# A change to a kernel

A Trainium2 kernel in Tile for eight cores. Each change is traced through the code before it is run; then its result is given, and at the end why.

## The inputs

From the reference program:

~~~python
D_MODEL = 1024
BATCH = 1
SEQ = 1024
DEPTH = 2
CHUNK = 64
Q_BLOCK = 128
N_MIXERS = 2
BRANCH_WIDTH = D_MODEL
IN_WIDTH = 4 * BRANCH_WIDTH
SB_HEADS = 16
SB_HEAD_DIM = BRANCH_WIDTH // SB_HEADS
DIFF_HEADS = 8
DIFF_HEAD_DIM = BRANCH_WIDTH // (2 * DIFF_HEADS)
N_DIFF_LAYERS = DEPTH // N_MIXERS
ALIBI_MAX_EXP = 8.0
RMS_EPS = 1e-6
NEG_INF = -1e30
kernel_name = "hybrid_stickbreak_diffattn_adaln_trunk"
_drawn_inputs = setup_float32
def setup_float32(seed: int = 0) -> dict:
    key = jax.random.key(0)
    ks = jax.random.split(key, 12)
    d = D_MODEL
    f = jnp.float32
    x = jax.random.normal(ks[0], (BATCH, SEQ, d), f)
    c = jax.random.normal(ks[1], (BATCH, d), f)
    w_ada = jax.random.normal(ks[2], (DEPTH, d, 3 * d), f) * (0.5 * d ** -0.5)
    b_ada = jax.random.normal(ks[3], (DEPTH, 3 * d), f) * 0.01
    g_pre = 1.0 + 0.1 * jax.random.normal(ks[4], (DEPTH, d), f)
    g_post = 1.0 + 0.1 * jax.random.normal(ks[5], (DEPTH, d), f)
    w_in = jax.random.normal(ks[6], (DEPTH, d, IN_WIDTH), f) * d ** -0.5
    w_out = jax.random.normal(ks[7], (DEPTH, BRANCH_WIDTH, d), f) * BRANCH_WIDTH ** -0.5
    diff_lambda = 0.1 * jax.random.normal(ks[8], (N_DIFF_LAYERS, 4, DIFF_HEAD_DIM), f)
    diff_subln = 1.0 + 0.1 * jax.random.normal(ks[9], (N_DIFF_LAYERS, 2 * DIFF_HEAD_DIM), f)
    return {"x": x, "c": c, "w_ada": w_ada, "b_ada": b_ada, "g_pre": g_pre, "g_post": g_post,
            "w_in": w_in, "w_out": w_out, "diff_lambda": diff_lambda, "diff_subln": diff_subln}
def setup_float32(seed=0):
    import zlib
    import numpy as np
    out = dict(_drawn_inputs(seed))
    spreads = {}
    factors = {'b_ada': 3.234}
    for name, (base, spread) in spreads.items():
        noise = np.random.default_rng([zlib.crc32(name.encode()), seed]).standard_normal(out[name].shape)
        drawn = base * np.exp(spread * noise) if base else spread * noise
        out[name] = __import__('jax').numpy.asarray(drawn.astype(out[name].dtype))
    for name, factor in factors.items():
        out[name] = (out[name] * factor).astype(out[name].dtype)
    return out
def setup_inputs():
    return {k: jnp.asarray(v).astype(jnp.bfloat16) for k, v in setup_float32(0).items()}
~~~

## The kernel

This version passes the check below. Parts that the changes do not touch are left out, as marked.

~~~python
import math
import ml_dtypes
import numpy as np
import concourse.bass as bass
import concourse.tile as tile
from concourse import mybir
ALL = ("core_a", "core_b", "hbm")
AF = mybir.ActivationFunctionType
OP = mybir.AluOpType
BF = mybir.dt.bfloat16
FH = mybir.dt.float16
# ... lines 12 to 17 stand in the diff
        "w_ada": (None, None, ALL),
        "b_ada": (None, ALL),
    }
def _constants(nc):
    eye = np.eye(128, dtype=np.float32)
    r = np.arange(128)
    strict = np.where(r[:, None] >= r[None, :], -1e30, 0.0).astype(np.float32)
    cb = np.concatenate([eye, strict, np.ones((128, 128), np.float32)], axis=1).astype(ml_dtypes.bfloat16)
    later = np.where(r[:, None] >= r[None, :], -8.0, 0.0)
    ch = np.concatenate([later, np.full((128, 128), -8.0)], axis=1).astype(np.float16)
    pair = (r[:, None] % 32 == r[None, :] % 32).astype(np.float32)
    cf = np.concatenate([eye, pair], axis=1)
    m = np.arange(1024)
    dist = np.abs(m[None, :] - 896 - r[:, None]).astype(np.float64)
    hidden = (m[None, :] >= 960) & (r[:, None] < 64)
    tab = np.stack([np.where(hidden, -1e30, -8.0 * 2.0 ** -(h + 1) * dist) for h in range(8)])
    tab = tab.reshape(1024, 1024).astype(np.float32)
    return (
        nc.inline_tensor(cb, "const_bf"),
        nc.inline_tensor(ch, "const_fh"),
        nc.inline_tensor(cf, "const_f32"),
        nc.inline_tensor(tab, "const_alibi"),
    )
def weave(a, b, na=1, nb=1):
    a, b = iter(a), iter(b)
    live = [True, True]
    while any(live):
        for t, (g, n) in enumerate(((a, na), (b, nb))):
            for _ in range(n):
                if live[t]:
                    try:
                        next(g)
                    except StopIteration:
                        live[t] = False
        yield
def chain(*gens):
    for g in gens:
        yield from g
def run(g):
    for _ in g:
        pass
def idle(n):
    for _ in range(n):
        yield
def kernel(tc, ins, outs):
    nc = tc.nc
    eng = mybir.EngineType
    from contextlib import ExitStack
    with ExitStack() as es:
        pools = (
            es.enter_context(tc.tile_pool(name="one", bufs=1)),
            es.enter_context(tc.tile_pool(name="wk", bufs=2)),
            es.enter_context(tc.tile_pool(name="wk3", bufs=5)),
            es.enter_context(tc.tile_pool(name="big", bufs=2, space=bass.MemoryType.PSUM)),
            es.enter_context(tc.tile_pool(name="sm", bufs=4, space=bass.MemoryType.PSUM)),
# ... lines 73 to 75 left out
def _body(tc, nc, ins, outs, one, wk, wk3, big_p, sm_p):
# ... lines 77 to 83 left out
    def big(dt=F32, shape=(128, 2, 512)):
        return big_p.tile(list(shape), dt, tag="big", name="big")
    def sm(shape, dt=F32):
        return sm_p.tile(list(shape), dt, tag="sm", name="sm")
    SYNC = mybir.DependencyInfo(mybir.DependencyClass.Sync, mybir.DependencyReason.DATA)
    def after(ins_, dep):
        tc.add_manual_dep(ins_.ins, dep.ins.name, SYNC, reason="keep bulk loads behind the exchange")
# ... lines 91 to 95 left out
    nc.scalar.dma_start(out=bada[:], in_=ins["b_ada"][:, :].unsqueeze(0))
# ... lines 97 to 103 left out
    ld(
        out=xo[:],
        in_=x[0].rearrange("(q r f) c -> q r f c", q=4, r=8)[:, bass.ds(pid, 1), :, :].rearrange("q r f c -> (q r) f c"),
# ... lines 107 to 112 left out
    ident_t = one.tile([128, 128], BF, name="ident")
    nc.gpsimd.memset(ident_t[:], 1.0)
    nc.gpsimd.affine_select(
# ... lines 116 to 118 left out
        compare_op=OP.is_equal,
# ... lines 120 to 124 left out
    def load_win(l, m):
        return ld(
            out=win[l][:, :, m, :],
            in_=w_in[l, :, bass.ds(pid * 128 + m * 1024, 128)].rearrange("(k p) c -> p k c", p=128),
# ... lines 129 to 133 left out
    alibi = one.tile([128, 1024], F32, name="alibi")
# ... lines 135 to 139 left out
    ident, strict, ones = ident_t[:], cbf[:, 128:256], cbf[:, 256:384]
    later8, ones8 = cfh[:, 0:128], cfh[:, 128:256]
    ident_f, pair_f = cf32[:, 0:128], cf32[:, 128:256]
    eps = one.tile([128, 1], F32, name="eps")
    nc.gpsimd.memset(eps[:], EPS)
    one_bf = one.tile([1, 1], BF, name="one_bf")
    nc.gpsimd.memset(one_bf[:], 1.0)
    def sigmoid_to(dst, src, tmp):
        nc.scalar.activation(out=tmp, in_=src, func=AF.Exp, scale=-1.0)
        nc.vector.tensor_scalar(tmp, tmp, 1.0, 1e30, OP.add, OP.min)
        nc.vector.reciprocal(dst, tmp)
    ce = one.tile([128, 8], F32, name="ce")
    sigmoid_to(ce[:], c_sb[:], ce[:])
    cond = one.tile([128, 8], BF, name="cond")
    after(win_k, nc.vector.tensor_tensor(cond[:], ce[:], c_sb[:], OP.mult))
    gv = one.tile([128, 32], F32, name="gv")
    svec, shvec, gate = [None, None], [None, None], [None, None]
    def ada(l):
        acc = [sm([128, 1])[:] for _ in range(3)]
        for k in range(8):
            for t in range(3):
                nc.tensor.matmul(
                    acc[t], wada[l][:, k, t * 128 : (t + 1) * 128], cond[:, k : k + 1], start=k == 0, stop=False
                )
            if k == 3:
                yield
        for t in range(3):
            nc.tensor.matmul(acc[t], bada[0:1, l, t * 128 : (t + 1) * 128], one_bf[:], start=False, stop=True)
        mine = one.tile([128, 3], F32, name=f"adamine{l}")
        for t in range(3):
            ada.evac = nc.vector.tensor_copy(mine[:, t : t + 1], acc[t])
        ac = one.tile([128, 8, 3], F32, name=f"adac{l}")
        with tc.collective(replica_groups=GROUPS, shared_outs=[ac[:]], sems=1) as cc:
            inc = cc.remote_dma_broadcast_einops(ac[:], mine[:], remote_sem=cc.sems[0], repeat="R p t -> S p R t")
            cc.wait_inc(cc.sems[0], inc, acquire=[ac[:]])
        ada_all[l] = ac[:].rearrange("p r t -> p (r t)")
        yield
        if l:
            scale_vec(l)
    ada_all = [None, None]
    def scale_vec(l):
        flat = ada_all[l]
        s = one.tile([128, 8], F32, name=f"s{l}")
        nc.vector.scalar_tensor_tensor(s[:], flat[:, 8:16], 1.0, gv[:, l * 8 : l * 8 + 8], OP.add, OP.mult)
        svec[l], shvec[l] = s, flat[:, 0:8]
# ... lines 185 to 200 stand in the diff
        return inc
    def gather_rows(dst, src):
        with tc.collective(replica_groups=GROUPS, shared_outs=[dst], sems=1) as cc:
            inc = send_rows(cc, cc.sems[0], dst, src)
            cc.wait_inc(cc.sems[0], inc, acquire=[dst])
    xoT = one.tile([128, 8, 128], F32, name="xoT")
    junk0 = wk.tile([128, 1024], BF, tag="th", name="junk")
    ss0 = one.tile([128, 1], F32, name="ss0")
    rs0 = one.tile([128, 1], F32, name="rs0")
    nc.scalar.activation(out=junk0[:], in_=xo[:], func=AF.Square, accum_out=ss0[:])
    rstd_to(rs0[:], ss0[:], 1.0 / 1024)
    xn = one.tile([128, 1024], BF, name="xn")
    nc.vector.tensor_scalar(xn[:], xo[:], rs0[:], None, OP.mult)
    g = ada(0)
    next(g)
    next(g)
    pt = sm([128, 8, 128], BF)
    for k in range(8):
        nc.tensor.transpose(pt[:, k, :], xn[:, k * 128 : (k + 1) * 128], ident)
    pgv = sm([128, 32], BF)
    nc.tensor.transpose(pgv[:], vec[:], ident[0:32, 0:32])
    nc.vector.tensor_copy(gv[:], pgv[:])
    scale_vec(0)
    ptr = sm([128, 8, 128], BF)
    for k in range(8):
        nc.tensor.transpose(ptr[:, k, :], xo[:, k * 128 : (k + 1) * 128], ident)
    after(load_win(0, 0), ada.evac)
    hs0 = [one.tile([128, 8, 64], BF, name=f"hs0{h}") for h in range(2)]
    tm = wk.tile([128, 8, 64], F32, name="t")
    nc.vector.tensor_tensor(tm[:], pt[:, :, 0:64], per_ch(svec[0][:]), OP.mult)
    mod = nc.vector.tensor_tensor(hs0[0][:], tm[:], per_ch(shvec[0]), OP.add)
    for k in range(8):
        nc.scalar.activation(
            out=hs0[1][:, k, :],
            in_=pt[:, k, 64:128],
            func=AF.Identity,
            scale=svec[0][:, k : k + 1],
            bias=shvec[0][:, k : k + 1],
        )
    with tc.collective(replica_groups=GROUPS, shared_outs=hT[0], sems=2) as cc:
        incs = [send_rows(cc, cc.sems[h], hT[0][h], hs0[h][:]) for h in range(2)]
        for h in range(2):
            cc.wait_inc(cc.sems[h], incs[h], acquire=[hT[0][h]])
    after(load_win(0, 3), mod)
    load_win(0, 2)
    ld(out=cfh[:], in_=cfh_d[:, :])
    with tc.issue_after(mod.ins):
        nc.vector.tensor_copy(xoT[:], ptr[:])
    run(g)
    qT = [one.tile([128, 1024], BF, name=f"qT{l}") for l in range(2)]
    kT = [one.tile([128, 1024], BF, name=f"kT{l}") for l in range(2)]
    vv = [one.tile([128, 8, 128], BF, name=f"vv{l}") for l in range(2)]
    gz0 = [one.tile([128, 512], F32, name=f"gz0{h}") for h in range(2)]
    zboth = one.tile([128, 2, 512], F32, name="zc", tag="z")
    zc = [zboth[:, h] for h in range(2)]
    def bulk_loads():
        wada[1] = one.tile([128, 8, 384], BF, tag="wada", name="wada1")
        src1 = ins["w_ada"][1].rearrange("(p k) c -> p k c", k=8)
        after(ld(out=wada[1][:], in_=src1), inproj_qk.first)
        ld(out=wout[0][:], in_=w_out[0].rearrange("(k p) c -> p k c", p=128))
        for m in range(4):
            load_win(1, m)
        ld(out=cf32[:], in_=cf32_d[:, :])
        ld(out=alibi[:], in_=alibi_d[bass.ds(pid * 128, 128), :])
# ... lines 265 to 273 stand in the diff
                if k % 2 == 1:
                    yield
            if m == 1:
                nc.scalar.copy(kT[l][:, cols], ps[:])
            else:
                nc.vector.tensor_copy(qT[l][:, cols], ps[:])
    inproj_qk.first = None
    def inproj0_vz(h):
        ps = sm([128, 512])
        for k in range(8):
            nc.tensor.matmul(ps[:], win[0][:, k, 3, :], hT[0][h][:, k, :, :, :], start=k == 0, stop=k == 7)
            if k % 2 == 1:
                yield
        nc.scalar.activation(out=gz0[h][:], in_=ps[:], func=AF.Softplus, scale=-1.0)
        nc.vector.tensor_copy(zc[h], ps[:])
        ps = sm([128, 4, 128])
        for i in range(4):
            for k in range(8):
                nc.tensor.matmul(
                    ps[:, i, :], hT[0][h][:, k, i // 2, 4 * (i % 2) : 4 * (i % 2) + 4, :], win[0][:, k, 2, :], start=k == 0, stop=k == 7
                )
            yield
        nc.vector.tensor_copy(vv[0][:, 4 * h : 4 * h + 4, :], ps[:])
    def gates0(h):
        nc.scalar.activation(out=gz0[h][:], in_=gz0[h][:], func=AF.Exp, scale=-1.0)
        nc.gpsimd.tensor_tensor(gz0[h][:], gz0[h][:], zc[h], OP.mult)
    class Stick:
        def __init__(self, h):
            self.h, self.q0, self.nj = h, 512 * h, 4 * (h + 1)
            self.off = [max(0, 128 * j - self.q0) for j in range(self.nj)] + [512]
            sp = one.tile([128, self.nj, 2, 512], FH, name=f"sp{h}", tag="spb" if h else "hf10")
            st = [one.tile([128, 2, 512], FH, name=f"st{h}{j}") for j in range(2)]
            if h:
                sh = one.tile([128, 4, 2, 512], FH, name="st1", tag="hf11")
                st += [sh[:, j] for j in range(4)]
            self.sp, self.st = [sp[:, j] for j in range(self.nj)], st
            self.after = [None] * self.nj
        def logits(self, ps, j, stop):
            off, q0 = self.off, self.q0
            diag = 128 * j >= q0
            for hd in range(2):
                pr = slice(hd * 64, hd * 64 + 64)
                nc.tensor.matmul(
                    ps[:, hd, off[j] : 512],
                    kT[0][pr, j * 128 : (j + 1) * 128],
                    qT[0][pr, q0 + off[j] : q0 + 512],
                    start=True,
                    stop=stop and not diag,
                )
            if diag:
                for hd in range(2):
                    nc.tensor.matmul(ps[:, hd, off[j] : off[j] + 128], ident, strict, start=False, stop=stop)
        def spread(self):
            off, sp, st, after, nj = self.off, self.sp, self.st, self.after, self.nj
            for j in reversed(range(nj)):
                ps = big()
                self.logits(ps, j, True)
                nc.scalar.activation(
                    out=sp[j][:, :, off[j] :], in_=ps[:, :, off[j] :], func=AF.Softplus, scale=0.125
                )
                if j == nj - 2:
                    after[j] = sp[j + 1]
                elif j < nj - 2:
                    a, b = off[j + 1], off[j + 2]
                    if b > a:
                        nc.vector.tensor_copy(st[j][:, :, a:b], sp[j + 1][:, :, a:b])
# ... lines 340 to 381 stand in the diff
        with tc.collective(replica_groups=GROUPS, shared_outs=[yr[:]], sems=1) as cc:
            inc = 0
            for q in range(n):
                inc += cc.remote_dma_broadcast_einops(
                    yr[:, :, q * 32 : q * 32 + 32],
                    y[:, q * 256 : q * 256 + 256],
                    remote_sem=cc.sems[0],
                    rearrange="R p (S f) -> S p R f",
# ... lines 390 to 398 stand in the diff
                    ps[:, n, :], wout[0][:, k, n * 128 : (n + 1) * 128], yr[:, k, :], start=k == 0, stop=k == 7
                )
# ... lines 401 to 435 stand in the diff
        nc.vector.tensor_scalar(gsub[:], gsub_c[:], 1.0 - LAM_INIT, None, OP.mult)
        d = one.tile([128, 2], F32, name="lamd")
        pr = one.tile([128, 2, 64], F32, name="lampr")
        for i in range(2):
            nc.vector.tensor_tensor_reduce(
                pr[:, i, :], lamv[:, 2 * i, :], lamv[:, 2 * i + 1, :], 1.0, 0.0, OP.mult, OP.add, d[:, i : i + 1]
            )
# ... lines 443 to 473 stand in the diff
            self.i, self.W = i, 128 * (i + 1)
        def probs(self):
            i, W = self.i, self.W
            if W <= 512:
                b = big()
                lp = [b[:, 0, :], b[:, 1, :]]
            else:
                lp = [big(shape=(128, 1024))[:] for _ in range(2)]
            for a in range(0, W, 512):
                for n in range(2):
                    pr = slice(n * 64, n * 64 + 64)
                    nc.tensor.matmul(
                        lp[n][:, a : min(a + 512, W)],
                        qT[1][pr, i * 128 : (i + 1) * 128],
                        kT[1][pr, a : min(a + 512, W)],
# ... lines 489 to 517 stand in the diff
            for a in range(0, i + 1, 4):
                b = min(a + 4, i + 1)
                wp = sm([128, 4, 128])
                for k in range(a, b):
                    for n in range(2):
# ... lines 523 to 529 stand in the diff
                if a:
                    nc.vector.tensor_copy(self.wt[:, a:b, :], wp[:, 0 : b - a, :])
                else:
                    nc.scalar.copy(self.wt[:, a:b, :], wp[:, 0 : b - a, :])
        def values(self):
            i = self.i
            po = sm([128, 128])
            for k in range(i + 1):
                nc.tensor.matmul(po[:], self.wt[:, k, :], vv[1][:, k, :], start=k == 0, stop=k == i)
# ... lines 539 to 545 stand in the diff
            i = self.i
            pt = sm([128, 128], BF)
            nc.tensor.transpose(pt[:], self.yy[:], ident)
            nc.vector.tensor_scalar(
                y1[i // 2][:, (i % 2) * 128 : (i % 2 + 1) * 128], pt[:], gsub[:], None, OP.mult
            )
    def diff(tiles):
        n = len(tiles)
        ds = [Diff(i) for i in tiles]
        for s in range(n + 3):
            if s < n:
                ds[s].probs()
                yield
            if 0 <= s - 3 < n:
                ds[s - 3].turn()
            if 0 <= s - 2 < n:
                ds[s - 2].values()
                yield
            if 0 <= s - 1 < n:
                ds[s - 1].combine()
                yield
    ggrow = one.tile([128, 256], F32, name="ggrow")
    x1r = [one.tile([128, 256], BF, name=f"x1r{t}") for t in range(4)]
    def final_prep():
        gb = one.tile([128, 8, 32], BF, name="gb")
        nc.vector.tensor_copy(gb[:], gate[1][:].unsqueeze(2).broadcast_to([128, 8, 32]))
        pg = sm([128, 256])
        for n in range(8):
            p0 = (n // 2) * 32
            nc.tensor.matmul(
                pg[p0 : p0 + 32, (n % 2) * 128 : (n % 2 + 1) * 128],
                gb[:, n, :],
                ident,
                start=True,
                stop=True,
# ... lines 581 to 590 stand in the diff
                nc.tensor.transpose(
                    pt[p0 : p0 + 32, (n % 2) * 128 : (n % 2 + 1) * 128],
                    xb[:, n, q * 32 : q * 32 + 32],
# ... lines 594 to 600 stand in the diff
            for cg in range(4):
                nc.tensor.matmul(
                    ps[cg * 32 : cg * 32 + 32, :],
                    yr[:, k, :],
                    wout[1][:, k, cg * 256 : (cg + 1) * 256],
                    start=k == 0,
                    stop=k == 7,
                    tile_position=(0, cg * 32),
                )
        yield
        junk = wk.tile([128, 256], BF, name="junk2")
        ss = wk.tile([128, 1], F32, name="ss2")
        nc.scalar.activation(out=junk[:], in_=ps, func=AF.Square, accum_out=ss[:])
        tt = wk.tile([128, 256], F32, tag="t", name="t2")
        nc.vector.tensor_tensor(tt[:], ps, ggrow[:], OP.mult)
        yield
        pss = sm([128, 1])
        nc.tensor.matmul(pss[:], pair_f, ss[:], start=True, stop=True)
        rs = wk.tile([128, 1], F32, name="rs2")
        rstd_to(rs[:], pss[:], 1.0 / 1024)
# ... lines 621 to 627 stand in the diff
            )
            cc.wait_inc(cc.sems[0], inc, acquire=[fa[:]])
        for cg in range(4):
            nc.sync.dma_start(
                out=out[0, t * 256 : (t + 1) * 256, cg * 256 : (cg + 1) * 256].rearrange("(R r) c -> r R c", r=32),
                in_=fa[cg * 32 : cg * 32 + 32, :, :],
            )
    A, B = Stick(0), Stick(1)
    run(inproj_qk(0, 0))
    bulk_loads()
    run(inproj0_vz(0))
    run(weave(A.spread(), inproj_qk(0, 1), 1, 2))
    run(weave(chain(idle(2), B.spread()), inproj0_vz(1)))
# ... lines 641 to 730 stand in the diff
~~~

## The check

Each version is built for the chip and then run in the instruction-level simulator with its race detector on. The run must end, and the outputs must be finite and agree with the reference within bounds. A version can fail by a data race, a semaphore race, a deadlock, NaN or inf, wrong values, a read of memory that it has not written, or a refusal by the build. The simulator fills memory that was never written with NaN and refuses most reads of bytes that still belong to an earlier tile. Tile gives a tile its slot at its first write; tiles of one tag take their slots in the order in which the code first writes them, while other ready work may be reordered; a deadlock over slots is found when the kernel is built.

## Change 1, to the kernel above

~~~diff
--- before.py
+++ after.py
@@ -12,6 +12,7 @@
 F32 = mybir.dt.float32
 GROUPS = [list(range(8))]
 EPS = 1e-6
+PIECES = ((0, 2), (2, 1), (3, 1))
 LAM_INIT = 0.8 - 0.6 * math.exp(-0.3)
 def input_shard_spec():
     return {
@@ -185,16 +186,16 @@
         g = one.tile([128, 8], F32, name=f"gg{l}")
         nc.vector.tensor_tensor(g[:], flat[:, 16:24], gv[:, 16 + l * 8 : 24 + l * 8], OP.mult)
         gate[l] = g
-    def rstd_to(dst, src, scale):
-        nc.scalar.activation(out=dst, in_=src, func=AF.Ln, scale=scale, bias=eps[:])
+    def rstd_to(dst, src, scale, e=None):
+        nc.scalar.activation(out=dst, in_=src, func=AF.Ln, scale=scale, bias=(e or eps)[:])
         nc.scalar.activation(out=dst, in_=dst, func=AF.Exp, scale=-0.5)
     def per_ch(v):
         return v.unsqueeze(2).broadcast_to([128, 8, 64])
     h0 = one.tile([128, 2, 8, 2, 8, 32], BF, name="h0T", tag="hw")
-    hT = [[h0[:, h] for h in range(2)], [None, None]]
+    hT = [[h0[:, h] for h in range(2)], [None] * 3]
     def send_rows(cc, sem, dst, src):
         inc = 0
-        for q in range(2):
+        for q in range(dst.shape[2]):
             inc += cc.remote_dma_broadcast_einops(
                 dst[:, :, q, :, :], src[:, :, q * 32 : q * 32 + 32], remote_sem=sem, repeat="R p c f -> S p c R f"
             )
@@ -265,9 +266,10 @@
         ld(out=lamv[:], in_=ins["diff_lambda"][0].partition_broadcast(128))
         ld(out=gsub_c[:], in_=ins["diff_subln"][0].unsqueeze(1))
     def inproj_qk(l, h):
-        cols = slice(h * 512, (h + 1) * 512)
+        r0, n = (PIECES[h][0] * 256, PIECES[h][1] * 256) if l else (h * 512, 512)
+        cols = slice(r0, r0 + n)
         for m in (1, 0):
-            ps = sm([128, 512])
+            ps = sm([128, n])
             for k in range(8):
                 mm = nc.tensor.matmul(ps[:], win[l][:, k, m, :], hT[l][h][:, k, :, :, :], start=k == 0, stop=k == 7)
                 inproj_qk.first = inproj_qk.first or mm
@@ -340,42 +342,76 @@
                     nc.vector.tensor_tensor(st[j][:, :, b:], sp[j + 1][:, :, b:], after[j + 1][:, :, b:], OP.add)
                     after[j] = st[j]
                 yield
-        def weights(self, j):
-            off, last = self.off, j == self.nj - 1
-            ps = big()
-            self.logits(ps, j, False)
-            for hd in range(2):
-                nc.tensor.matmul(ps[:, hd, off[j] :], later8, self.sp[j][:, hd, off[j] :], start=False, stop=last)
-            if not last:
-                for hd in range(2):
-                    nc.tensor.matmul(
-                        ps[:, hd, off[j + 1] :], ones8, self.after[j][:, hd, off[j + 1] :], start=False, stop=True
+        def attend(self, pc, ahead=1):
+            qa, nq = PIECES[pc]
+            lo, n = qa * 256 - self.q0, nq * 256
+            hi, per = lo + n, 512 // n
+            off = [max(o, lo) for o in self.off]
+            nj = sum(o < hi for o in off)
+            pv = sm([128, n])
+            def weights(js):
+                ps = big(shape=(128, per, 2, n))
+                for i, j in enumerate(js):
+                    for hd in range(2):
+                        pr = slice(hd * 64, hd * 64 + 64)
+                        nc.tensor.matmul(
+                            ps[:, i, hd, off[j] - lo :],
+                            kT[0][pr, j * 128 : (j + 1) * 128],
+                            qT[0][pr, self.q0 + off[j] : self.q0 + hi],
+                            start=True,
+                            stop=False,
+                        )
+                w = wk3.tile([128, per, 2, n], BF, tag="e", name="w")
+                for i, j in enumerate(js):
+                    a, last = off[j] - lo, j == nj - 1
+                    for hd in range(2):
+                        if 128 * j >= self.q0 + lo:
+                            nc.tensor.matmul(ps[:, i, hd, a : a + 128], ident, strict, start=False, stop=False)
+                    for hd in range(2):
+                        nc.tensor.matmul(
+                            ps[:, i, hd, a:], later8, self.sp[j][:, hd, off[j] : hi], start=False, stop=last
+                        )
+                    if not last:
+                        for hd in range(2):
+                            nc.tensor.matmul(
+                                ps[:, i, hd, off[j + 1] - lo :],
+                                ones8,
+                                self.after[j][:, hd, off[j + 1] : hi],
+                                start=False,
+                                stop=True,
+                            )
+                groups = [js] if all(off[j] == lo for j in js) else [[j] for j in js]
+                for gr in groups:
+                    i0, i1, a = gr[0] - js[0], gr[-1] - js[0] + 1, off[gr[0]] - lo
+                    nc.scalar.activation(
+                        out=w[:, i0:i1, :, a:], in_=ps[:, i0:i1, :, a:], func=AF.Exp, scale=0.125
                     )
-            w = wk3.tile([128, 2, 512], BF, tag="e", name="w")
-            nc.scalar.activation(out=w[:, :, off[j] :], in_=ps[:, :, off[j] :], func=AF.Exp, scale=0.125)
-            return w
-        def values(self, pv, j, w):
-            for hd in range(2):
-                nc.tensor.matmul(
-                    pv[hd * 64 : hd * 64 + 64, self.off[j] :],
-                    vv[0][:, j, hd * 64 : hd * 64 + 64],
-                    w[:, hd, self.off[j] :],
-                    start=j == 0,
-                    stop=j == self.nj - 1,
-                )
-        def attend(self, ahead):
-            pv = sm([128, 512])
-            ws = []
-            for j in range(self.nj):
-                ws.append(self.weights(j))
-                if j >= ahead:
-                    self.values(pv, j - ahead, ws[j - ahead])
-                yield
-            for j in range(self.nj - ahead, self.nj):
-                self.values(pv, j, ws[j])
-                yield
-            self.y = one.tile([128, 512], BF, name=f"y0{self.h}")
-            nc.vector.tensor_tensor(self.y[:], pv[:], gz0[self.h][:], OP.mult)
+                return w
+            def values(js, w):
+                for i, j in enumerate(js):
+                    a = off[j] - lo
+                    for hd in range(2):
+                        nc.tensor.matmul(
+                            pv[hd * 64 : hd * 64 + 64, a:],
+                            vv[0][:, j, hd * 64 : hd * 64 + 64],
+                            w[:, i, hd, a:],
+                            start=j == 0,
+                            stop=j == nj - 1,
+                        )
+            todo = []
+            for j0 in range(0, nj, per):
+                js = list(range(j0, min(j0 + per, nj)))
+                todo.append((js, weights(js)))
+                if len(todo) > ahead:
+                    values(*todo.pop(0))
+                yield
+            while todo:
+                values(*todo.pop(0))
+                yield
+            y = one.tile([128, n], BF, name=f"y0{pc}")
+            nc.vector.tensor_tensor(y[:], pv[:], gz0[self.h][:, lo:hi], OP.mult)
+            y0[pc] = y
+    y0 = [None] * 3
     def exchange(y, name):
         n = y.shape[-1] // 256
         yr = one.tile([128, 8, n * 32], BF, name=name)
@@ -390,9 +426,13 @@
                 )
             cc.wait_inc(cc.sems[0], inc, acquire=[yr[:]])
         return yr
-    x1 = [one.tile([128, 8, 64], F32, name=f"x1{h}") for h in range(2)]
-    def outproj0(h, yr):
-        ps = sm([128, 8, 64])[:]
+    x1 = [one.tile([128, 8, 32 * n], F32, name=f"x1{pc}") for pc, (_, n) in enumerate(PIECES)]
+    def outproj0(pc, yr):
+        qa, nq = PIECES[pc]
+        w = nq * 32
+        def per_c(v):
+            return v.unsqueeze(2).broadcast_to([128, 8, w])
+        ps = sm([128, 8, w])[:]
         for n in range(8):
             for k in range(8):
                 nc.tensor.matmul(
@@ -401,35 +441,35 @@
             if n % 4 == 3:
                 yield
         rs = wk.tile([128, 64], F32, name="rs64")
-        rs_b = rs[:].unsqueeze(1).broadcast_to([128, 8, 64])
-        def total(src):
-            dst = sm([128, 64])[:]
+        rs_b = rs[:, 0:w].unsqueeze(1).broadcast_to([128, 8, w])
+        def square(src):
             sq = wk.tile([128, 8, 64], BF, name="sq")
-            nc.scalar.activation(out=sq[:], in_=src, func=AF.Square)
-            yield
+            nc.scalar.activation(out=sq[:, :, 0:w], in_=src, func=AF.Square)
+            return sq
+        def total(sq):
+            dst = sm([128, w])
             for k in range(8):
-                nc.tensor.matmul(dst, ones, sq[:, k, :], start=k == 0, stop=k == 7)
-            yield
-            rstd_to(rs[:], dst, 1.0 / 1024)
-        gy = wk.tile([128, 8, 64], F32, name="t")
-        g = total(ps)
-        next(g)
-        nc.vector.tensor_tensor(gy[:], ps, per_ch(gate[0][:]), OP.mult)
+                nc.tensor.matmul(dst[:], ones, sq[:, k, 0:w], start=k == 0, stop=k == 7)
+            rstd_to(rs[:, 0:w], dst[:], 1.0 / 1024)
+        sq = square(ps)
+        t = wk.tile([128, 8, 64], F32, name="t")
+        gy = t[:, :, 0:w]
+        nc.vector.tensor_tensor(gy, ps, per_c(gate[0][:]), OP.mult)
         yield
-        yield from g
-        nc.vector.tensor_tensor(gy[:], gy[:], rs_b, OP.mult)
-        nc.vector.tensor_tensor(x1[h][:], gy[:], xoT[:, :, h * 64 : h * 64 + 64], OP.add)
-        g = total(x1[h][:])
-        next(g)
-        xs = wk.tile([128, 8, 64], F32, name="t")
-        nc.vector.tensor_tensor(xs[:], x1[h][:], per_ch(svec[1][:]), OP.mult)
+        total(sq)
+        nc.vector.tensor_tensor(gy, gy, rs_b, OP.mult)
+        nc.vector.tensor_tensor(x1[pc][:], gy, xoT[:, :, qa * 32 : qa * 32 + w], OP.add)
+        sq = square(x1[pc][:])
+        t = wk.tile([128, 8, 64], F32, name="t")
+        xs = t[:, :, 0:w]
+        nc.vector.tensor_tensor(xs, x1[pc][:], per_c(svec[1][:]), OP.mult)
         yield
-        yield from g
-        nc.vector.tensor_tensor(xs[:], xs[:], rs_b, OP.mult)
+        total(sq)
+        nc.vector.tensor_tensor(xs, xs, rs_b, OP.mult)
         hs = wk.tile([128, 8, 64], BF, name="hs")
-        nc.vector.tensor_tensor(hs[:], xs[:], per_ch(shvec[1]), OP.add)
-        hT[1][h] = one.tile([128, 8, 2, 8, 32], BF, tag=f"hf1{h}", name=f"h1T{h}")
-        gather_rows(hT[1][h][:], hs[:])
+        nc.vector.tensor_tensor(hs[:, :, 0:w], xs, per_c(shvec[1]), OP.add)
+        hT[1][pc] = one.tile([128, 8, nq, 8, 32], BF, name=f"h1T{pc}", **({"tag": "hf10"} if pc == 0 else {}))
+        gather_rows(hT[1][pc][:], hs[:, :, 0:w])
     gsub = one.tile([128, 1], F32, name="gsub")
     neglam = one.tile([128, 1], F32, name="neglam")
     def lam_setup():
@@ -443,31 +483,33 @@
         e = one.tile([128, 2], F32, name="lame")
         nc.scalar.activation(out=e[:], in_=d[:], func=AF.Exp)
         nc.vector.scalar_tensor_tensor(neglam[:], e[:, 1:2], -LAM_INIT, e[:, 0:1], OP.add, OP.subtract)
-    def inproj1_vz(h):
-        for i2 in range(2):
+    def inproj1_vz(pc):
+        qa, nq = PIECES[pc]
+        for q in range(nq):
             ps = sm([128, 2, 2, 128])
             for ii in range(2):
-                i = 2 * i2 + ii
                 for k in range(8):
                     nc.tensor.matmul(
                         ps[:, ii, :, :],
-                        hT[1][h][:, k, i // 2, 4 * (i % 2) : 4 * (i % 2) + 4, :],
+                        hT[1][pc][:, k, q, 4 * ii : 4 * ii + 4, :],
                         win[1][:, k, 2:4, :],
                         start=k == 0,
                         stop=k == 7,
                     )
                 yield
-            t0 = 4 * h + 2 * i2
+            t0 = 2 * (qa + q)
             nc.vector.tensor_copy(vv[1][:, t0 : t0 + 2, :], ps[:, :, 0, :])
             nc.scalar.copy(gz1[:, t0 : t0 + 2, :], ps[:, :, 1, :])
-    def gates1(h):
-        z = gz1[:, 4 * h : 4 * h + 4, :]
-        th = wk.tile([128, 4, 128], F32, tag="th", name="th")
-        nc.vector.tensor_scalar(th[:], z, -80.0, None, OP.max)
-        nc.scalar.activation(out=th[:], in_=th[:], func=AF.Exp, scale=-1.0)
-        nc.scalar.activation(out=th[:], in_=th[:], func=AF.Ln, bias=1.0)
-        nc.scalar.activation(out=th[:], in_=th[:], func=AF.Exp, scale=-1.0)
-        nc.vector.tensor_tensor(z, th[:], z, OP.mult)
+    def gates1(pc):
+        qa, nq = PIECES[pc]
+        z = gz1[:, 2 * qa : 2 * (qa + nq), :]
+        thb = wk.tile([128, 4, 128], F32, tag="th", name="th")
+        th = thb[:, 0 : 2 * nq, :]
+        nc.vector.tensor_scalar(th, z, -80.0, None, OP.max)
+        nc.scalar.activation(out=th, in_=th, func=AF.Exp, scale=-1.0)
+        nc.scalar.activation(out=th, in_=th, func=AF.Ln, bias=1.0)
+        nc.scalar.activation(out=th, in_=th, func=AF.Exp, scale=-1.0)
+        nc.gpsimd.tensor_tensor(z, th, z, OP.mult)
     y1 = [one.tile([128, 256], BF, name=f"y1{t}") for t in range(4)]
     class Diff:
         def __init__(self, i):
@@ -489,29 +531,30 @@
                         start=True,
                         stop=True,
                     )
-            self.es, self.ds = [], []
+            self.es = []
+            sums = []
             for n in range(2):
                 lg = wk.tile([128, 1024], F32, tag="lg", name="lg")
                 mx = wk3.tile([128, 1], F32, tag="mx", name="mx")
                 nc.vector.tensor_tensor_reduce(
-                    lg[:, 0:W], lp[n][:, 0:W], alibi[:, 1024 - W :], 1.0, -3.0e38, OP.add, OP.max, mx[:]
-                )
-                nm = wk3.tile([128, 1], F32, tag="nm", name="nm")
-                nc.vector.tensor_scalar(nm[:], mx[:], -0.125, None, OP.mult)
+                    lg[:, 0:W], lp[n][:, 0:W], alibi[:, 1024 - W :], -0.125, 3.0e38, OP.add, OP.min, mx[:]
+                )
                 e = wk3.tile([128, 1024], BF, tag="e", name="e")
                 sm_ = wk3.tile([128, 1], F32, tag="sumx", name="sumx")
                 nc.scalar.activation(
-                    out=e[:, 0:W], in_=lg[:, 0:W], func=AF.Exp, scale=0.125, bias=nm[:], accum_out=sm_[:]
-                )
-                rc = wk3.tile([128, 1], F32, tag="rc", name="rc")
-                nc.vector.reciprocal(rc[:], sm_[:])
-                d = wk3.tile([128, 128], BF, tag="d", name="d")
-                if n == 0:
-                    nc.vector.tensor_scalar(d[:], ident, rc[:], None, OP.mult)
-                else:
-                    nc.vector.tensor_scalar(d[:], ident, rc[:], neglam[:], OP.mult, OP.mult)
+                    out=e[:, 0:W], in_=lg[:, 0:W], func=AF.Exp, scale=-1.0, bias=mx[:], accum_out=sm_[:]
+                )
                 self.es.append(e)
-                self.ds.append(d)
+                sums.append(sm_)
+            sl = wk3.tile([128, 1], F32, tag="sl", name="sl")
+            nc.vector.tensor_tensor(sl[:], sums[0][:], neglam[:], OP.mult)
+            self.eb = wk3.tile([128, 1], F32, tag="eb", name="eb")
+            nc.vector.scalar_tensor_tensor(self.eb[:], sums[0][:], EPS, sums[0][:], OP.mult, OP.mult)
+            rc = wk3.tile([128, 1], F32, tag="rc", name="rc")
+            nc.vector.reciprocal(rc[:], sums[1][:])
+            d = wk3.tile([128, 128], BF, tag="d", name="d")
+            nc.vector.tensor_scalar(d[:], ident, rc[:], sl[:], OP.mult, OP.mult)
+            self.ds = [ident, d[:]]
         def combine(self):
             i = self.i
             self.wt = wk3.tile([128, 8, 128], BF, tag="e", name="wt")
@@ -523,7 +566,7 @@
                         nc.tensor.matmul(
                             wp[:, k - a, :],
                             self.es[n][:, k * 128 : (k + 1) * 128],
-                            self.ds[n][:],
+                            self.ds[n],
                             start=n == 0,
                             stop=n == 1,
                         )
@@ -539,7 +582,7 @@
             junk = wk.tile([128, 128], BF, name="junk1")
             rs = wk.tile([128, 1], F32, name="rs1")
             nc.scalar.activation(out=junk[:], in_=po[:], func=AF.Square, accum_out=rs[:])
-            rstd_to(rs[:], rs[:], 1.0 / 128)
+            rstd_to(rs[:], rs[:], 1.0 / 128, self.eb)
             self.yy = wk.tile([128, 128], BF, name="yy")
             nc.vector.scalar_tensor_tensor(self.yy[:], po[:], rs[:], gz1[:, i, :], OP.mult, OP.mult)
         def turn(self):
@@ -581,10 +624,11 @@
                 tile_position=(0, p0),
             )
         nc.vector.tensor_copy(ggrow[:], pg[:])
-    def rows_back(h):
+    def rows_back(pc):
+        qa, nq = PIECES[pc]
         xb = wk.tile([128, 8, 64], BF, name="xb")
-        nc.vector.tensor_copy(xb[:], x1[h][:])
-        for q in range(2):
+        nc.vector.tensor_copy(xb[:, :, 0 : nq * 32], x1[pc][:])
+        for q in range(nq):
             pt = sm([128, 256], BF)
             for n in range(8):
                 p0 = (n // 2) * 32
@@ -594,7 +638,7 @@
                     ident,
                     tile_position=(0, p0),
                 )
-            nc.vector.tensor_copy(x1r[2 * h + q][:], pt[:])
+            nc.vector.tensor_copy(x1r[qa + q][:], pt[:])
     def outproj1(t, yr):
         ps = sm([128, 256])[:]
         for k in range(8):
@@ -621,7 +665,7 @@
         yield
         fin = wk.tile([128, 256], BF, name="fin")
         nc.vector.scalar_tensor_tensor(fin[:], tt[:], rs[:], x1r[t][:], OP.mult, OP.add)
-        fa = one.tile([128, 8, 256], BF, name=f"fa{t}")
+        fa = one.tile([128, 8, 256], BF, name=f"fa{t}", tag=f"fa{t % 2}")
         with tc.collective(replica_groups=GROUPS, shared_outs=[fa[:]], sems=1) as cc:
             inc = cc.remote_dma_broadcast_einops(
                 fa[:], fin[:], remote_sem=cc.sems[0], repeat="R p f -> S p R f"
@@ -641,90 +685,108 @@
     load_wout1()
     nc.scalar.preload_act_table_set("natural_log_exp_and_others")
     gates0(0)
-    run(weave(A.attend(1), ada(1)))
-    yra = exchange(A.y, "yr00")
+    run(weave(A.attend(0), ada(1)))
+    yr = [None] * 3
+    yr[0] = exchange(y0[0], "yr00")
     gates0(1)
     gz1 = one.tile([128, 8, 128], F32, name="gz1", tag="z")
     final_prep()
-    run(weave(B.attend(1), chain(idle(4), outproj0(0, yra)), 1, 3))
-    yrb = exchange(B.y, "yr01")
+    def step(*gs, n=1):
+        for _ in range(n):
+            for g in gs:
+                next(g, None)
+    o0 = outproj0(0, yr[0])
+    at = B.attend(1)
+    step(at)
+    step(o0)
+    step(at)
+    step(o0, n=2)
+    run(at)
+    yr[1] = exchange(y0[1], "yr01")
+    at = B.attend(2)
+    step(at)
+    step(o0)
+    step(at)
+    run(o0)
+    o1 = outproj0(1, yr[1])
+    step(o1, n=3)
+    step(at)
+    step(o1)
+    step(at)
+    run(o1)
+    run(at)
+    yr[2] = exchange(y0[2], "yr02")
     lam_setup()
-    def step(g, n=1):
-        for _ in range(n):
-            next(g, None)
     gq = inproj_qk(1, 0)
-    step(gq, 4)
+    step(gq, n=4)
     rows_back(0)
-    g0, gv_ = outproj0(1, yrb), inproj1_vz(0)
-    step(g0, 3)
-    step(gq, 2)
-    step(g0)
+    o2 = outproj0(2, yr[2])
+    step(o2, n=3)
+    step(gq, n=2)
+    step(o2)
     run(gq)
+    gv_ = inproj1_vz(0)
     step(gv_)
-    step(g0, 2)
-    step(gv_, 2)
-    run(g0)
-    step(gv_, 2)
+    run(o2)
+    run(gv_)
     D = [Diff(i) for i in range(8)]
     D[0].probs()
     D[1].probs()
     gates1(0)
+    run(inproj_qk(1, 1))
     D[0].combine()
     D[2].probs()
-    gq = inproj_qk(1, 1)
-    step(gq, 2)
+    run(inproj1_vz(1))
     D[0].values()
     D[1].combine()
     D[3].probs()
-    step(gq, 2)
+    run(inproj_qk(1, 2))
     D[0].turn()
     D[1].values()
     D[2].combine()
-    step(gq, 2)
+    D[7].probs()
+    run(inproj1_vz(2))
     D[1].turn()
-    yr10 = exchange(y1[0], "yr10")
+    y1r = [None] * 4
+    y1r[0] = exchange(y1[0], "yr10")
     D[2].values()
     D[3].combine()
-    run(gq)
-    D[7].probs()
-    gv_ = inproj1_vz(1)
-    step(gv_)
+    D[6].probs()
+    gates1(2)
+    rows_back(1)
+    rows_back(2)
     D[2].turn()
     D[3].values()
-    step(gv_)
-    D[6].probs()
+    D[7].combine()
+    f = outproj1(0, y1r[0])
+    step(f)
     D[3].turn()
-    yr11 = exchange(y1[1], "yr11")
-    step(gv_, 3)
-    D[7].combine()
+    y1r[1] = exchange(y1[1], "yr11")
+    D[5].probs()
+    step(f)
+    D[7].values()
+    D[6].combine()
+    run(f)
+    f = outproj1(1, y1r[1])
+    step(f)
+    D[7].turn()
+    D[4].probs()
     gates1(1)
-    rows_back(1)
-    g1 = outproj1(0, yr10)
-    step(g1)
-    D[7].values()
-    D[5].probs()
-    step(g1)
-    D[6].combine()
-    run(g1)
-    D[7].turn()
-    g1 = outproj1(1, yr11)
-    step(g1)
     D[6].values()
-    D[4].probs()
-    step(g1)
+    step(f)
+    D[5].combine()
     D[6].turn()
-    yr13 = exchange(y1[3], "yr13")
-    D[5].combine()
-    run(g1)
+    y1r[3] = exchange(y1[3], "yr13")
+    run(f)
+    D[4].combine()
     D[5].values()
-    D[4].combine()
-    g1 = outproj1(3, yr13)
-    step(g1)
+    f = outproj1(3, y1r[3])
+    step(f)
+    D[4].values()
     D[5].turn()
-    D[4].values()
-    step(g1)
     D[4].turn()
-    yr12 = exchange(y1[2], "yr12")
-    run(g1)
-    run(outproj1(2, yr12))
+    step(f)
+    y1r[2] = exchange(y1[2], "yr12")
+    run(f)
+    run(outproj1(2, y1r[2]))
     manual.__exit__(None, None, None)
~~~

### Trace

**Step 1. The hunks.**
- `PIECES` adds a global: pieces of 2, 1 and 1 row blocks of 256.
- `rstd_to` takes an optional bias tile. `hT[1]` gets three entries, and `send_rows` loops `dst.shape[2]` times.
- `inproj_qk` uses `n` columns of 512 or 256.
- `Stick.attend` is rewritten: `big` tiles of `(128, per, 2, n)`, `w` in tag `e`, `pv` of `n` columns, results in `y0[pc]`.
- `outproj0` works on widths 64 or 32. `h1T0` keeps tag `hf10`; the other two take their own slots.
- `inproj1_vz`, `gates1` and `rows_back` go by piece; the last multiply of `gates1` moves to gpsimd.
- `Diff.probs` uses a negated min, one scaled diagonal, and tiles `sl` and `eb`. `values` passes `eb`.
- `fa` shares two tags. The main schedule is reordered.

**Step 2. Small helpers.** `(e or eps)[:]` picks `self.eb`, written in `probs` before `values` runs. In `send_rows`, `dst.shape[2]` is 2 for `h0` and piece 0, and 1 for the other pieces, so `src` is cut into 32-column parts that fit. `inproj_qk(1, 1)` has `r0 = 512, n = 256`; `inproj_qk(1, 2)` has `r0 = 768`. The 1024 columns are covered exactly once.

**Step 3. `attend`, indices.** Piece 0: `lo = 0, n = 512, per = 1, nj = 4`, on Stick A. Piece 1: `q0 = 512, lo = 0, hi = 256, per = 2`; offsets below 256 are j = 0 to 5, so `nj = 6`. Piece 2: `lo = 256, hi = 512, nj = 8`.

Is `after[4]` written where piece 1 reads it? It reads columns 128 to 256. In `spread`, j = 4 has `off[5] = 128, off[6] = 256`, and the copy `st[j][:, :, a:b]` fills exactly these. For the pair (4, 5) the offsets differ, so `groups` is `[[4], [5]]` and each Exp reads only written columns. The indexing is sound.

**Step 4. `attend`, banks.** `ps = big(shape=(128, per, 2, n))` is 4 KiB per partition, hence two banks. With `n = 512` the two heads sit at bytes 0 and 2048, one bank each. With `n = 256` a head is 1024 bytes: bank 0 holds i = 0 with heads 0 and 1, bank 1 holds i = 1 with both heads. Heads therefore share a bank in pieces 1 and 2, where the old `ps[:, hd, ...]` of 512 columns gave each its own.

Does the accumulation survive that? For piece 1, j = 0, i = 0, the PE receives:
1. hd = 0 logits, `start=True`, columns 0 to 255 of bank 0, 128 output partitions.
2. hd = 1 logits, `start=True`, columns 256 to 511 of the same bank, 128 partitions.
3. hd = 0, `later8`, `start=False`.
4. hd = 1, `later8`, `start=False`.
5. `ones8` for each head, `start=False`.

The Trainium skill's PSUM page states that a first matmul of a group clears the written bits over the whole 2 KiB bank on every quadrant it writes, and that two groups open at once there cannot both do so. Matmul 2 clears the bits that matmul 1 set. Matmul 3 finds bits clear over columns 0 to 255 and overwrites the logits with `later8` times `sp`. Matmul 5 then adds to that. Head 1 keeps its logits, since nothing starts after it in the bank.

Head 0 consequently leaves with exp(0.125 × penalty) and no q·k term. On a diagonal block, such as j = 4, the first overwrite is `ident, strict` on 128 columns; `later8` then adds there and overwrites the remaining columns. The mask stays, the logits do not. A middle pair (2, 3) behaves like the first; piece 2's last pair (6, 7) has j = 6 at `a = 0` and j = 7 at `a = 128`, with the same loss.

**Step 5. Is the result finite?** The stale terms are `-8` times softplus sums, or -1e30 in the mask, so Exp gives values from 0 to about 1. No NaN arises. Rows 512 to 1023 of the first layer get head 0 weights with no logits, on every core. These flow through `y0[1]`, `y0[2]`, `outproj0` and the residual into the output.

**Step 6. Row tiles in one bank.** The logits of hd = 0 contract partitions 0 to 63, those of hd = 1 partitions 64 to 127: `pr = slice(hd * 64, hd * 64 + 64)`. These are different row tiles, issued next to each other into one bank and the same quadrants. The TensorE and PSUM rules of the Trainium skill leave such writes for software to order. Only queue order stands here, so a bank conflict is a second fault of the same lines. Whether the detector counts two TensorE writes as a race is not settled by the printed code; the lost logits do not depend on it.

**Step 7. `outproj0` and gathers.** For pieces 1 and 2, `w = 32`; `ps` is `[128, 8, 32]`, and each n finishes its k loop before the next starts, so its shared bank is harmless. `sq[:, :, 0:w]`, `rs[:, 0:w]` and `hs[:, :, 0:w]` are written before they are read. `h1T0` needs 8 × 2 × 8 × 32 × 2 = 8192 bytes, the size of A's `sp`, whose last reader is `A.attend(0)`. Two new 4 KiB `h1T` tiles balance two `fa` tiles saved.

**Step 8. `Diff`.** The scaled sum is -0.125 times (logit + alibi), its min is -0.125 times the max, and Exp with scale -1 and bias `mx` matches the earlier softmax numerator, provided the scale multiplies the stored elements. Dividing by sum 0 is deferred: weights are e0 + e1·neglam·s0/s1, and the bias EPS·s0² restores the normalisation. The lines agree. The gpsimd product in `gates1` has only SBUF operands, which that engine may read.

**Step 9. Slots of tag `e`, five.** After D0 and D1 `probs` and `wt` of D0, all five are held. D2's two take those D0's `combine` frees; D1's `wt` follows `D[0].values()`. Later, D7, the D3 `wt` and D6 again make five, each request after its release in code order. No cycle appears. `yy` has two slots, and D5 and D4 are the only pair live together.

**Step 10. Weighing.** The overwritten head 0 logits of steps 4 and 5 follow from the PSUM page's rule on written bits. The row-tile conflict would be reported earlier if the detector models it, but that is only possible. The forecast is finite values that disagree with the reference.

Verdict before the run: it gives wrong values (chance of passing: 17 in 100).

### Result

The version failed with a data race.

~~~text
concourse.bass_interp.WorkerRaceCondition: Worker process crashed during simulation: 1 (exit code 1), 2 (exit code 1), 3 (exit code 1), 4 (exit code 1), 5 (exit code 1), 6 (exit code 1), 7 (exit code 1), 8 (exit code 1)
Worker 1 raised bass_rust.PsumBankConflict: PSUM bank conflict (core 0): PE WRITE(big_625) and the earlier PE WRITE(big_625) both use PSUM bank 0, partitions 0-31, and nothing orders them: the earlier instruction is PE instruction #540 and engine PE is only synchronized with PE instructions through #522. PSUM collision: two Tensor Engine matmuls from different row tiles (stationary operands at SBUF partitions 0 and 64, tiling mode 64x128) write the same PSUM bank quadrant (partitions 0-127 and 0-127) without ordering. The PE array runs different row tiles of one tiling mode concurrently; on tr [cut]
Prior Instruction I-626 :  PE Matmult out=[dt.float32@big_625_set:[[1024, 128], [1, 256]]] in=[dt.bfloat16@qT0_254_set+512:[[1024, 64], [1, 256]], dt.bfloat16@kT0_256_set:[[1024, 64], [1, 128]]] start_tensor_calc=True stop_tensor_calc=False tile_size=(64, 128) tile_position=(0, 0) ldweights=False  layer=timed_kernel
Current Instruction I-627 :  PE Matmult out=[dt.float32@big_625_set+256:[[1024, 128], [1, 256]]] in=[dt.bfloat16@qT0_254_set+66048:[[1024, 64], [1, 256]], dt.bfloat16@kT0_256_set+65536:[[1024, 64], [1, 128]]] start_tensor_calc=True stop_tensor_calc=False tile_size=(64, 128) tile_position=(64, 0) ldweights=False  layer=timed_kernel
Prior Instruction Traceback:
File "kernel.py", line 76, in kernel
_body(tc, nc, ins, outs, *pools)
File "kernel.py", line 700, in _body
step(at)
File "kernel.py", line 697, in step
next(g, None)
File "kernel.py", line 404, in attend
todo.append
~~~

## Trying a fix

Step 6 found this, on the layout of step 4: I-626 (head 0, partition 0) and I-627 (head 1, partition 64, `+256`) both write bank 0 of `big_625`. Heads need separate banks; each block's group must also close before the next block's `start=True` clears that bank.

~~~diff
--- before.py
+++ after.py
@@ -351,10 +351,11 @@
             pv = sm([128, n])
             def weights(js):
-                ps = big(shape=(128, per, 2, n))
+                ps = big(shape=(128, 2, per, n))
+                w = wk3.tile([128, 2, per, n], BF, tag="e", name="w")
                 for i, j in enumerate(js):
                     for hd in range(2):
                         pr = slice(hd * 64, hd * 64 + 64)
                         nc.tensor.matmul(
-                            ps[:, i, hd, off[j] - lo :],
+                            ps[:, hd, i, off[j] - lo :],
                             kT[0][pr, j * 128 : (j + 1) * 128],
                             qT[0][pr, self.q0 + off[j] : self.q0 + hi],
@@ -362,18 +363,16 @@
                             stop=False,
                         )
-                w = wk3.tile([128, per, 2, n], BF, tag="e", name="w")
-                for i, j in enumerate(js):
                     a, last = off[j] - lo, j == nj - 1
                     for hd in range(2):
                         if 128 * j >= self.q0 + lo:
-                            nc.tensor.matmul(ps[:, i, hd, a : a + 128], ident, strict, start=False, stop=False)
+                            nc.tensor.matmul(ps[:, hd, i, a : a + 128], ident, strict, start=False, stop=False)
                     for hd in range(2):
                         nc.tensor.matmul(
-                            ps[:, i, hd, a:], later8, self.sp[j][:, hd, off[j] : hi], start=False, stop=last
+                            ps[:, hd, i, a:], later8, self.sp[j][:, hd, off[j] : hi], start=False, stop=last
                         )
                     if not last:
                         for hd in range(2):
                             nc.tensor.matmul(
-                                ps[:, i, hd, off[j + 1] - lo :],
+                                ps[:, hd, i, off[j + 1] - lo :],
                                 ones8,
                                 self.after[j][:, hd, off[j + 1] : hi],
@@ -385,5 +384,5 @@
                     i0, i1, a = gr[0] - js[0], gr[-1] - js[0] + 1, off[gr[0]] - lo
                     nc.scalar.activation(
-                        out=w[:, i0:i1, :, a:], in_=ps[:, i0:i1, :, a:], func=AF.Exp, scale=0.125
+                        out=w[:, :, i0:i1, a:], in_=ps[:, :, i0:i1, a:], func=AF.Exp, scale=0.125
                     )
                 return w
@@ -395,5 +394,5 @@
                             pv[hd * 64 : hd * 64 + 64, a:],
                             vv[0][:, j, hd * 64 : hd * 64 + 64],
-                            w[:, i, hd, a:],
+                            w[:, hd, i, a:],
                             start=j == 0,
                             stop=j == nj - 1,
~~~

Since `per * n` is 512, head hd fills exactly bank hd, so a bank sees one 64-row tile position only. Block i = 0 has finished accumulating when block i = 1 starts, and the clear leaves its data. Both tiles keep their sizes, 4 KiB and 2 KiB per partition, and tag `e` its five slots. The remaining risk is a later fault in the reordered second layer that the early stop hid; the printed indices there look sound. Chance of passing: 80 in 100.

The patched version passed the check.

The check passes with each head in its own bank and each block's accumulation closed before the next begins, which cures the fault; it was not run on a chip. The patch gives up issuing both blocks' logits before their mask and penalty matmuls.

## Why change 1 failed

The deciding rule is in the message and on the Trainium skill's PSUM page: matmuls of different row tiles of one tiling mode may not write one bank and quadrant unordered. The page measured error 1004 on trn2 for such pairs at four or more fp32 columns. These write 256 each, so by that measurement they are wide enough to raise the error on a chip. Before the change, 512 columns per head kept the two heads in separate banks.

The trace in hindsight. Step 6 found the exact lines and then left them open: "Whether the detector counts two TensorE writes as a race is not settled by the printed code". The check's list names data races without mentioning PSUM banks, but the result files this bank conflict under data race.

Step 10 then called a report of this conflict "only possible". Nothing beyond queue order held the pair apart on any schedule, and the two `start=True` logits matmuls stand before any `later8` matmul, so the conflict is met first. The forecast of a run that ends with finite wrong values was therefore false: the simulator stopped at the conflict.

The lost logits of steps 4 and 5 follow from the written-bit rule on the printed layout, but that outcome was never run. The patched version does not have this second fault either. Each head has its own bank, and the next block's `start=True` comes only after the previous block's last accumulating matmul. It clears bits and keeps the finished data.

To carry over. When a change alters the shape or layout of a PSUM tile written by matmuls from different row tiles of one tiling mode, work out which 2 KiB bank and which quadrants each output falls in: where two of them share a bank and a quadrant, queue order alone does not protect them.
